# A change to a kernel

A Trainium2 kernel in raw Bass. Each change is traced through the code before it is run; then its result is given, and at the end why.

## The inputs

From the reference program:

~~~python
D_MODEL = 1024
BATCH = 1
SEQ = 512
DEPTH = 2
GRID_W = 64
CTX_LEN = 256
N_EVEN = (DEPTH + 1) // 2
N_ODD = DEPTH // 2
EPS = 1e-6
NA_HEADS = 8
NA_DH = 64
NA_W = NA_HEADS * NA_DH
NA_WIN_R = 8
NA_WIN_C = 16
DN_HEADS = 4
DN_DK = 128
DN_DV = 128
DN_QK_W = DN_HEADS * DN_DK
DN_W = DN_HEADS * DN_DV
DN_CONV_W = 2 * DN_QK_W + DN_W
DN_CONV = 5
DN_CHUNK = 64
MIX0_W = NA_W + DN_W
OFF_DN = 3 * NA_W
OFF_AB = OFF_DN + DN_CONV_W
OFF_Z = OFF_AB + 4 * DN_HEADS
IN0_W = OFF_Z + MIX0_W
HY_W = D_MODEL
HY_ORDER = 2
HY_DIRS = 2
HY_CONV = 3
HY_EMB = 33
HY_BANDS = (HY_EMB - 1) // 2
HY_FFN = 64
HY_TARGET = 1e-2
HY_DECAY_MIN = math.log(HY_TARGET) / 1.5
HY_DECAY_MAX = math.log(HY_TARGET) / 0.3
IN1_W = (HY_ORDER + 1) * HY_W + HY_W
N_MIXERS = 2
NORM_EPS = 1e-6
N_HEADS = 16
N_KV_HEADS = 4
HEAD_DIM = D_MODEL // N_HEADS
KV_GROUP = N_HEADS // N_KV_HEADS
Q_BLOCK = 128
ROPE_THETA = 10000.0
ROPE_PAIRS = HEAD_DIM // 4
RWKV_HEAD = 64
RWKV_HEADS = D_MODEL // RWKV_HEAD
def setup_inputs(seed=0):
    out = dict(first_inputs(seed))
    for name, value in second_inputs(seed + 1).items():
        if name != "x":
            out[name + "_2"] = value
    return out
def setup_inputs(seed=0):
    import zlib
    import numpy as np
    out = dict(_drawn_inputs(seed))
    spreads = {}
    factors = {'rwkv_k_k_2': 4.462, 'rwkv_ln_g_2': 4.603, 'rwkv_ln_b_2': 4.345}
    for name, (base, spread) in spreads.items():
        noise = np.random.default_rng([zlib.crc32(name.encode()), seed]).standard_normal(out[name].shape)
        drawn = base * np.exp(spread * noise) if base else spread * noise
        out[name] = jnp.asarray(drawn.astype(out[name].dtype))
    for name, factor in factors.items():
        out[name] = (out[name] * factor).astype(out[name].dtype)
    return out
~~~

## The kernel

This version passes the check below. Parts that the changes do not touch are left out, as marked.

~~~python
import math
from contextlib import ExitStack
import numpy as np
import concourse.bass as bass
from concourse import mybir
F32 = mybir.dt.float32
ALU = mybir.AluOpType
ACT = mybir.ActivationFunctionType
AX = mybir.AxisListType
ADD, SUB, MUL, MAX, MIN = ALU.add, ALU.subtract, ALU.mult, ALU.max, ALU.min
D = 1024
KT = 8
NX = 512
NC = 256
NT = NX + NC
RNG = ((0, NX), (NX, NC))
# ... lines 17 to 20 left out
MEM = 49100
class Sig:
    def __init__(self, sem, owner):
        self.sem, self.owner, self.n, self.count = sem, owner, 0, {}
    def up(self, *key, by=1):
        self.n += by
        self.count[key] = self.n
        if self.owner is not None:
            self.owner.last = (self.sem, self.n)
        return self.sem, by
    def at(self, *key):
        return self.sem, self.count.get(key, 0)
class Quiet:
    def then_inc(self, *_):
        return self
    def wait_ge(self, *_):
        return self
# ... lines 38 to 41 left out
    def activation(self, *_, **k):
        return self
    def tensor_tensor(self, *_, **k):
        return self
    def tensor_scalar(self, *_, **k):
        return self
    def scalar_tensor_tensor(self, *_, **k):
        return self
# ... lines 50 to 61 left out
    def dma_start(self, *_, **k):
        return self
# ... lines 64 to 66 left out
    def wait_ge(self, sem, value):
        assert value > 0 or isinstance(self.h, Quiet), (self.name, sem)
        if self.seen.get(id(sem), 0) < value:
            self.h.wait_ge(sem, value)
            self.seen[id(sem)] = value
# ... lines 72 to 74 left out
        self.mem = es.enter_context(nc.sbuf_tensor("mem", [128, MEM], F32))
# ... lines 76 to 90 left out
    def alloc(self, n):
        a = self.mem[:, self.top:self.top + n]
        self.top += n
        assert self.top <= MEM, self.top
        return a
    def a3(self, x, y):
        return self.alloc(x * y).rearrange("p (a b) -> p a b", b=y)
    def sig(self, name, owner=None):
        s = self.sigs.get(name)
        if s is None:
            s = self.sigs[name] = Sig(self.es.enter_context(self.nc.semaphore(name)), None)
        s.owner = self.eng[owner] if owner else None
        return s
    def fetch(self, view, src):
        self.ring.fetch(view, src)
    def take(self, view):
        return self.ring.take(view)
# ... lines 108 to 118 left out
        at, out = MEM - sum(sizes), []
# ... lines 120 to 124 left out
    def __init__(self, K, name, slots, tag=0):
        self.tag = tag
        self.K, self.name, self.slots, self.fetched, self.taken, self.spent_at = K, name, slots, 0, 0, {}
# ... lines 128 to 139 left out
        for sig, key in self.spent_at.get(n - m, ()):
            sp.wait_ge(*sig.at(*key))
        sp.h.dma_start(view(self.slots[self.slot(n)]), src).then_inc(*self.landed(n).up(self.tag, n, by=16))
    def take(self, view):
        n = self.taken
        self.taken += 1
        self.K.pe.wait_ge(*self.landed(n).at(self.tag, n))
        return n, view(self.slots[self.slot(n)])
# ... lines 148 to 168 left out
    for _ in weave(*streams):
# ... lines 170 to 214 left out
    P = np.zeros((128, 128))
# ... lines 216 to 229 left out
def C(K, n, j=None, w=128):
    o, n_ = CN[n]
    return K.cn[:, o:o + n_] if j is None else K.cn[:, o + j * w:o + (j + 1) * w]
def PVC(K, n, j=0, w=1):
    o, _ = PV[n]
# ... lines 235 to 237 left out
    o, _ = CN["eps"]
    return K.cn[:, o + i:o + i + 1]
def vacant(K, b):
    for sig, key in K.busy.get(b, ()):
        K.pe.wait_ge(*sig.at(*key))
def slabs(cols, mslab=2):
    nm = cols[1] // 128
    return [(cols[0] + m * 128, m, min(mslab, nm - m)) for m in range(0, nm, mslab)]
def linear_pe(K, tag, cols, act, ranges, banks, ev, beside=None, across=0):
    pe, lin, i = K.pe, K.sig("lin", "pe"), 0
    if across:
        (r0, rn), = ranges
# ... lines 250 to 274 left out
def linear_sp(K, w, cols, beside=None, tiles=2, skip=0):
    for c, m, n in slabs(cols)[skip:]:
        K.fetch(kn(n * 128), wsrc(w, c, n * 128))
        for _ in range(tiles if beside else 0):
            next(beside, None)
# ... lines 280 to 282 left out
        for ri, (r0, rn) in enumerate(ranges):
# ... lines 284 to 286 left out
ALL = tuple(range(8))
def setup(K):
    K.busy = {}
    K.cn = K.alloc(_cnn)
    K.pvt = K.alloc(_pvn)
    K.xall = K.alloc(KT * NT)
    K.xt = K.xall[:, 0:KT * NX].rearrange("p (k n) -> p k n", n=NX)
    K.xc = K.xall[:, KT * NX:KT * NT].rearrange("p (k n) -> p k n", n=NC)
    rows = K.alloc(1024)
    K.rows, K.rowmem = [rows[:, 0:512], rows[:, 512:1024]], rows[:, 0:512]
    K.csmem, K.spare = K.alloc(512), K.alloc(1)
    K.cs = {n: K.csmem[:, j * 256:j * 256 + 256].rearrange("p (a b) -> p a b", b=32) for j, n in enumerate(("c", "c2"))}
    K.mv = {n: K.a3(nt, 2) for n, (_, nt, _) in MODS.items()}
# ... lines 300 to 306 left out
    def act():
        for n in ("c", "c2"):
            K.act.wait_ge(*zero.at(n))
            K.act.h.activation(K.cs[n][:, :, 0:2], PVC(K, n, 0, 16).rearrange("p (a b) -> p a b", b=2), ACT.Silu).then_inc(*gate.up(n))
# ... lines 311 to 319 left out
def mod_stream(K, banks, bq, jobs, ring=None):
    ring = ring or K.ring
    if bq in banks:
        plan = [x for i in range(len(jobs)) for x in ((i, None), (None, i))]
    else:
        plan = [(i if i < len(jobs) else None, i - 1 if i else None) for i in range(len(jobs) + 1)]
# ... lines 326 to 328 left out
    bank = lambda i: banks[i % len(banks)]
# ... lines 330 to 367 left out
        for i, _ in plan:
# ... lines 369 to 376 left out
def modulated(K, name, i):
    return K.sig("mod_out", "dve").at(name, i * 8 + 4)
def scaled(K, name, i_sh, o):
    return (lambda k, ri: o[:, k, ri:ri + 1]), (lambda k, ri: K.mv[name][:, i_sh * 8 + k, ri:ri + 1])
def scales(K, name, i_sh, i_sc, g, o=None):
    mv, sc = K.mv[name], K.sig("scales", "dve")
# ... lines 383 to 389 left out
class Norm:
    def __init__(self, K, tag, src, ranges, ready, sq, acc, rs, banks, gain=None):
        self.K, self.tag, self.src, self.ready, self.sq, self.acc, self.rsb, self.banks = K, tag, src, ready, sq, acc, rs, banks
# ... lines 393 to 410 left out
        K, tag, sqs, pl, part = self.K, self.tag, self.sqs, self.pl, self.part
# ... lines 412 to 423 left out
    def sums(self):
        K, tag, sqs, sm, pl, part = self.K, self.tag, self.sqs, self.sm, self.pl, self.part
# ... lines 426 to 436 left out
        R = self.sets()[:len(self.R)]
# ... lines 438 to 443 left out
        K, tag = self.K, self.tag
        K.act.h.activation(q, ss, ACT.Ln, bias=E_(K, EPS6), scale=1.0 / D).then_inc(*self.rs.up(tag, *name, 0))
        K.act.wait_ge(*self.rs.at(tag, *name, 0))
        K.act.h.activation(q, q, ACT.Exp, scale=-0.5).then_inc(*self.rs.up(tag, *name, 1))
    def chain(self):
        K, tag, V, ml, q, r = self.K, self.tag, self.K.dve, self.ml, self.gain[3], self.rsb
# ... lines 450 to 460 left out
        r0, rn = self.R[ri][1]
        return self.rsb[:, r0:r0 + rn]
    def apply(self, dst, post, late=()):
        return apply_norm(self.K, self.tag, self.src, dst, [x for _, x in self.R], self.factors, post, late)
def apply_norm(K, tag, src, dst, ranges, factors, post, late, first=0):
    ml, out = K.sig("nrm_mul", "dve"), K.sig("nrm_out", "act")
    for sig, key in late:
        K.act.wait_ge(*sig.at(*key))
    for ri, (r0, rn) in sorted(enumerate(ranges), key=lambda x: x[0] != first):
# ... lines 470 to 482 left out
def XR(K, m, r0):
    return K.xt[:, m, :] if r0 == 0 else K.xc[:, m, :]
def residual(K, tag, name, gi, cols, ranges, banks, beside=None, ready=None):
    lin, ev = K.sig("lin", "pe"), K.sig("res", "dve")
    K.dve.wait_ge(*modulated(K, name, gi))
    for i, m, ri, r0, rn, p in linear_tiles(K, cols, ranges, banks):
# ... lines 489 to 493 left out
        K.dve.h.scalar_tensor_tensor(out=x, in0=p, scalar=K.mv[name][:, gi * 8 + m, ri:ri + 1], in1=x, op0=MUL, op1=ADD).then_inc(*ev.up(tag, i))
# ... lines 495 to 502 left out
    S = [m[:, i * 768:i * 768 + 768] for i in range(4)]
    return {"all": m, "S": [S[0:2], S[2:4]], "pt": [m[:, 3072:4608], m[:, 4608:6144]],
            "st": [[K.alloc(2) for _ in range(2)] for _ in range(4)]}
def attend(K, tag, pairs, R, ready, bias_in=None):
    jobs = [(p, t) for p in range(len(pairs)) for t in range(pairs[p].nqt)]
# ... lines 508 to 510 left out
    ex, pa, ov = (K.sig(f"at_{x}", "act") for x in ("exp", "copy2", "out"))
# ... lines 512 to 515 left out
    before = [sum(groups(j) for j in range(i)) for i in range(n)]
# ... lines 517 to 588 left out
        V = K.dve
# ... lines 590 to 635 left out
    def pool():
        for i in range(n):
            for o in range(2):
                w = R["S"][i % 2][o][:, 0:of(i).nt * 128]
                K.pool.wait_ge(*rc.at(tag, i, o))
                K.pool.h.tensor_scalar(w, w, stat(i, o, 1), None, MUL).then_inc(*nm.up(tag, i, o))
            yield
        yield
        yield
    first = [next(j for j in range(n) if jobs[j][0] == p) for p in range(len(pairs))]
# ... lines 646 to 648 left out
    I = K.ins
    mark0 = K.top
    K.id64 = K.alloc(64)
# ... lines 652 to 654 left out
    ot = K.a3(KT, NX)
# ... lines 656 to 658 left out
    mem = ot.rearrange("p k n -> p (k n)")
# ... lines 660 to 663 left out
    for _ in range(3):
# ... lines 665 to 674 left out
    K.top = mark1
    deltanet(K, ht, hap, ot)
    K.fence()
    K.top = mark1
    n = even_out(K, hap, ot)
    K.fence()
    K.top = mark0
    return n
def neighbourhood(K, ht, hap, ot):
    I, W = K.ins, K.ins["e_w_in"]
    qT, kT, vt = K.a3(4, NX), K.a3(4, NT), K.a3(6, 512)
    R = attention_memory(K)
# ... lines 687 to 690 left out
    lin, ea, ev = K.sig("lin", "pe"), K.sig("qk_copy", "act"), K.sig("v_copy", "dve")
# ... lines 692 to 694 left out
    col = lambda ap: ap.rearrange("p (c r) -> p c r", r=8)
# ... lines 696 to 710 left out
        for i, m, ri, r0, rn, p in linear_tiles(K, (0, 512), RNG[:1], ALL):
# ... lines 712 to 714 left out
        for i, m, ri, r0, rn, p in linear_tiles(K, (512, 512), RNG, ALL):
# ... lines 716 to 739 left out
    def result(p, ps):
        dst = by_col(ot[:, p, :])
        return [(dst[:, 8:64, :], col(ps[:, 0:448])), (dst[:, 0:8, :], col(ps[:, 448:512]))]
# ... lines 743 to 745 left out
    at_pe, at_dve, at_act, at_pool, first = attend(K, "na", pairs, R, [(ea, ("nk", 7)), (ev, ("nv", 11))], lambda p, o: (bad, (p, o)))
# ... lines 747 to 786 left out
def deltanet(K, ht, hap, ot):
    I, W = K.ins, K.ins["e_w_in"]
    qT, kT = K.a3(4, NX), K.a3(4, NT)
    kt, vt = K.a3(6, 512), K.a3(6, 512)
# ... lines 791 to 797 left out
    K.top = mark2
    delta_scan(K, ot, hap, qT, kT, kt, vt, G, BE, GC, EGC, E2, EGL)
def delta_inputs(K, ht, hap, qT, kT, kt, vt):
    W = K.ins["e_w_in"]
# ... lines 802 to 806 left out
    zero, lin, ones, tr = K.sig("dn_pad0", "pool"), K.sig("lin", "pe"), K.sig("dn_ones", "pe"), K.sig("dn_turn", "pe")
# ... lines 808 to 819 left out
    def pool():
        for i, s in enumerate(pad):
            K.pool.h.memset(s, 0.0).then_inc(*zero.up(i))
# ... lines 823 to 832 left out
    def sums(j):
        for ri, (r0, rn) in enumerate(ranges(j)):
            b = 4 + ri
            vacant(K, b)
            K.pe.wait_ge(*sil.at(j, 1))
            K.pe.h.matmul(K.ps[b][:, 0:rn], C(K, "ones"), sq[j % 3][:, r0:r0 + rn], start=True, stop=True).then_inc(*ones.up(j, ri))
            K.busy[b] = [(nrm, (j, ri))]
# ... lines 840 to 918 left out
def delta_gates(K, ht, G, BE, AB, T1, T2, ea, GC, EGC, GL, E2, EGL):
    W = K.ins["e_w_in"]
# ... lines 921 to 928 left out
        K.busy[4] = [(dv, ("ab",))]
# ... lines 930 to 941 left out
        K.act.h.activation(T2, T2, ACT.Exp, scale=-1.0).then_inc(*va.up("exp"))
        K.act.wait_ge(*va.at("exp"))
        K.act.h.activation(T2, T2, ACT.Ln, bias=E_(K, ONE)).then_inc(*va.up("ln"))
# ... lines 945 to 951 left out
        V = K.dve
# ... lines 953 to 977 left out
def delta_scan(K, ot, hap, qT, kT, kt, vt, G, BE, GC, EGC, E2, EGL):
    first = K.ring.fetched
# ... lines 980 to 987 left out
    S = K.rows
    gate, scl = K.sig("un_gate", "pool"), K.sig("un_scale", "pool")
    pr, ch = K.sig("un_prod", "pe"), K.sig("ch_prod", "pe")
# ... lines 991 to 995 left out
    on = lambda e: slice(64 * e, 64 * e + 64)
# ... lines 997 to 1010 left out
        K.busy[a] = [(ux, (d, i, "x"))] + ([(ex, (d, i, "qs"))] if x else [])
# ... lines 1012 to 1149 left out
    def product(bank, *terms):
        for h in range(4):
            ins = group(K.pe, K.ps[bank][:, HS[h]], [(l(h), r(h)) for l, r in terms])
        return ins
# ... lines 1154 to 1282 left out
    def pe():
        for h in range(4):
            vacant(K, h)
            K.pe.wait_ge(*sq.at(h, 0))
            K.pe.h.matmul(K.ps[h], C(K, "ones"), gm[h], start=True, stop=True).then_inc(*sm.up(h))
            K.busy[h] = [(sq, (h, 1))]
    def act():
        for sig, key in K.od_done:
            K.act.wait_ge(*sig.at(*key))
        for h in range(4):
            K.act.h.activation(gm[h], ot[:, 4 + h, :], ACT.Square).then_inc(*sq.up(h, 0))
        for h in range(4):
            K.act.wait_ge(*sm.at(h))
            K.act.h.activation(gm[h], K.ps[h], ACT.Ln, bias=E_(K, EPS6), scale=1.0 / 128).then_inc(*sq.up(h, 1))
            K.act.wait_ge(*sq.at(h, 1))
            K.act.h.activation(gm[h], gm[h], ACT.Exp, scale=-0.5).then_inc(*sq.up(h, 2))
    def dve():
        for h in range(4):
            K.dve.wait_ge(*sq.at(h, 2))
            K.dve.h.scalar_tensor_tensor(out=ot[:, 4 + h, :], in0=ot[:, 4 + h, :], scalar=PVC(K, "dn_g"), in1=gm[h], op0=MUL, op1=MUL).then_inc(*gn.up(h))
# ... lines 1303 to 1306 left out
def gate_and_out(K, tag, wz, zcols, wo, src, sil, mod, mods=None, banks=ALL, m0=0, ready=None):
    zs, zm, lin = K.sig("z_silu", "act"), K.sig("z_mul", "dve"), K.sig("lin", "pe")
# ... lines 1309 to 1313 left out
    def pe():
        linear_pe(K, tag + "z", zcols, hap, RNG[:1], banks, zs, m_pe)
        linear_pe(K, tag + "o", (0, 1024), gated, RNG[:1], banks, K.sig("res", "dve"), m_pe)
    def act():
        for i, m, ri, r0, rn, p in linear_tiles(K, zcols, RNG[:1], banks):
            K.act.wait_ge(*lin.at(tag + "z", i))
            if i >= 2:
                K.act.wait_ge(*zm.at(tag, m0 + i - 2))
            K.act.h.activation(sil[i % 2], p, ACT.Silu).then_inc(*zs.up(tag + "z", i))
    def dve():
        for i in range(8 - m0):
            K.dve.wait_ge(*zs.at(tag + "z", i))
            if ready:
                K.dve.wait_ge(*ready.at(i))
            K.dve.h.tensor_tensor(src[:, m0 + i, :], src[:, m0 + i, :], sil[i % 2], MUL).then_inc(*zm.up(tag, m0 + i))
            if m_dve:
                next(m_dve, None)
        if x_ready:
            K.dve.wait_ge(*x_ready[0].at(*x_ready[1]))
# ... lines 1333 to 1345 left out
def even_out(K, hap, ot):
    I = K.ins
# ... lines 1348 to 1363 left out
    done = residual(K, "eo", "e_mod_b", 2, (0, 1024), RNG[:1], ALL[:7], rest)
# ... lines 1365 to 1418 left out
    def pe(self, l):
        K = self.K
        vacant(K, l)
        for s in self.ld:
            K.pe.wait_ge(*s.at())
        if l:
            K.pe.wait_ge(*self.sa.at(0))
        K.pe.h.matmul(K.ps[l][0:64, :], self.w[l], self.src[l], start=True, stop=True).then_inc(*self.ff.up(l))
        K.busy[l] = [(self.sn, (l, 0))]
    def dve(self, l):
        K = self.K
        f, b = (PVC(K, f"{n}{l + 1}")[0:64, :] for n in "fb")
        K.dve.wait_ge(*self.ff.at(l))
        sine_dve(K, l, self.dst[l], K.ps[l][0:64, :], f, b, self.tmp[l])
    def act(self, l):
        self.K.act.wait_ge(*self.sn.at(l, 5))
        self.K.act.h.activation(self.dst[l], self.dst[l], ACT.Sin).then_inc(*self.sa.up(l))
def hyena(K, norm):
    I = K.ins
# ... lines 1438 to 1450 left out
    mix = long_convolutions(K, ht, yo, F, Fi, Fh, K.h2, xs, sq, hap, lf)
    K.act.wait_ge(*mix[0].at(*mix[1]))
    gate_and_out(K, "h", I["o_w_in"], (3072, 1024), I["o_w_out"], yo, sq, (hap, None))
    done = residual(K, "ho", "o_mod_b", 2, (0, 1024), RNG[:1], ALL)
# ... lines 1455 to 1467 left out
def long_convolutions(K, ht, yo, F, Fi, Fh, h2, xs, sq, hap, lf):
    I, wi = K.ins, K.ins["o_w_in"]
    G, Y = K.a3(8, 512), K.a3(8, 512)
# ... lines 1471 to 1475 left out
    half = [K.alloc(256) for _ in range(2)]
# ... lines 1477 to 1482 left out
    w3, ss, lin, gm, tu, fw, iv = (K.sig(n, "pe") for n in ("hy_w3", "hy_ss", "lin", "hy_G", "hy_turn", "hy_fwd", "hy_inv"))
# ... lines 1484 to 1491 left out
    order = {}
# ... lines 1493 to 1656 left out
    def dve():
        V = K.dve
        for it, hf, o in rounds:
# ... lines 1660 to 1684 left out
            for f in range(4):
                pa, pb = K.ps[2 * (f % 2)], K.ps[2 * (f % 2) + 1]
                gr, gi = G[:, f, :], G[:, 4 + f, :]
# ... lines 1688 to 1730 left out
class Seven:
    def __init__(self, K, tag, i, kt, w, mem, operand, out, bank):
        self.K, self.key, self.kt, self.w, self.operand, self.out, self.bank = K, (tag, i), kt, w, operand, out, bank
# ... lines 1734 to 1740 stand in the diff
    def take(self):
        self.n, s = self.K.take(lambda b: b[:, 0:self.kt * 512].rearrange("p (k n) -> p k n", n=256))
        s = s.rearrange("p (j h) n -> p j h n", h=2)
        self.a = lambda r, h: s[:, :, h - 1, r * 128 - 128:r * 128]
    def product(self, n):
        K, key = self.K, self.key
        vacant(K, self.bank[n])
        if n in (1, 2, 4):
            lhs = self.a(*{1: (1, 1), 2: (1, 2), 4: (2, 2)}[n])
        else:
            lhs = self.S[{5: 0, 6: 1, 7: 2, 3: 3}[n]]
            K.pe.wait_ge(*self.sm.at(key, n))
        group(K.pe, self.ps[n], ((lhs[:, j, :], self.operand(n, j)) for j in range(self.kt)), self.kt).then_inc(*self.pr.up(key, n))
        K.busy[self.bank[n]] = [(self.cp, (key,)) if n == 1 else (self.ou, (key, {2: "11", 3: "12", 4: "21", 5: "22", 6: "u2", 7: "u3"}[n]))]
        if n == 4:
            K.ring.spent(self.n, self.pr, key, 4)
    def sums(self):
# ... lines 1758 to 1765 stand in the diff
        P.h.tensor_tensor(S[1], S[0], a(1, 1), SUB).then_inc(*sm.up(key, 6))
        P.wait_ge(*sm.at(key, 6))
        P.h.tensor_tensor(S[3], a(1, 2), S[1], SUB).then_inc(*sm.up(key, 3))
    def first(self):
        K, key = self.K, self.key
        K.act.wait_ge(*self.pr.at(key, 1))
        if self.before:
            K.act.wait_ge(*self.ou.at(self.before, "u2"))
        K.act.h.activation(self.p1, self.ps[1], ACT.Copy).then_inc(*self.cp.up(key))
    def result(self, name):
# ... lines 1776 to 1780 left out
        if name == "12":
            V.wait_ge(*pr.at(key, 6))
            V.h.tensor_tensor(self.u2, self.p1, ps[6], ADD).then_inc(*ou.up(key, "u2"))
            V.wait_ge(*ou.at(key, "u2"))
            V.h.tensor_tensor(out["12"], self.u2, ps[5], ADD).then_inc(*ou.up(key, "u4"))
            V.wait_ge(*ou.at(key, "u4"))
            V.h.tensor_tensor(out["12"], out["12"], ps[3], ADD).then_inc(*ou.up(key, "12"))
        if name == "22":
            V.wait_ge(*pr.at(key, 7))
            V.h.tensor_tensor(self.u3, self.u2, ps[7], ADD).then_inc(*ou.up(key, "u3"))
            V.wait_ge(*ou.at(key, "u3"))
            V.h.tensor_tensor(out["22"], self.u3, ps[5], ADD).then_inc(*ou.up(key, "22"))
        if name == "21":
            V.wait_ge(*pr.at(key, 4))
            V.h.tensor_tensor(out["21"], self.u3, ps[4], ADD).then_inc(*ou.up(key, "21"))
SEVEN = (1, 2, 3, 5, 6, 7, 4)
# ... lines 1797 to 1802 stand in the diff
    name, tag = f"mod_b{l}", f"ff{l}"
    total = ranges[-1][0] + ranges[-1][1]
    w = total // 2
    ht = K.a3(KT, total)
    four = lambda: K.a3(4, w)
    ht1, ht2, ht4 = four(), four(), four()
    hd = {n: four() for n in (1, 2, 3, 4, 5, 6, 7)}
    mem = {"S": [K.alloc(2048) for _ in range(2)], "p1": [K.alloc(w) for _ in range(2)], "u2": K.alloc(w), "u3": K.alloc(w)}
    tmp = {n: K.alloc(w) for n in RESULTS}
    sg0 = K.top
    sg = {n: K.alloc(w) for n in RESULTS}
# ... lines 1814 to 1816 left out
    nrm, sv, pr = K.sig("nrm_out", "act"), K.sig("sv_out", "dve"), K.sig("sv_prod", "pe")
    tp, td = K.sig("ff_tpool", "pool"), K.sig("ff_tdve", "dve")
    sil, hid, res = K.sig("ff_silu", "act"), K.sig("ff_hid", "dve"), K.sig("res", "dve")
    half = lambda k, h: ht[:, k, h * w:h * w + w]
    def up_operand(n, j):
# ... lines 1822 to 1829 left out
        return {4: ht4[:, j, :], 5: ht1[:, j, :], 6: ht2[:, j, :], 7: half(2 * j, 1)}[n]
    def hidden_operand(c):
        def operand(n, j):
            if n in (1, 2, 3):
                K.pe.wait_ge(*hid.at(tag, c, j, {1: "11", 2: "21", 3: "22"}[n]))
            else:
                K.pe.wait_ge(*tp.at(tag, c, j, n))
            return hd[n][:, j, :]
        return operand
    chunks = [range(0, 4), range(4, 8), range(8, 11)]
    plan = []
    for c, pairs in enumerate(chunks):
# ... lines 1842 to 1857 stand in the diff
            if n == 1:
                u.take()
            u.product(n)
    def act():
        for i, (kind, c, j, m, u) in enumerate(units):
            if i != 1:
                u.first()
            if i == 0:
                units[1][4].first()
            if kind == "g":
                for n in RESULTS:
                    K.act.wait_ge(*sv.at(u.key, n))
                    K.act.h.activation(sg[n], sg[n], ACT.Silu).then_inc(*sil.up(tag, m, n))
    def sums():
# ... lines 1872 to 1881 left out
        for i, (kind, c, j, m, u) in enumerate(units):
            if i + 1 < len(units):
                units[i + 1][4].sums()
            if kind == "u":
                b11, b21, b22, t4, t1, t2, b12 = (hd[n][:, j, :] for n in (1, 2, 3, 4, 5, 6, 7))
# ... lines 1887 to 1890 left out
                P.h.tensor_tensor(t1, b12, b11, SUB).then_inc(*tp.up(tag, c, j, 5))
                P.wait_ge(*hid.at(tag, c, j, "22"))
                P.wait_ge(*tp.at(tag, c, j, 5))
                P.h.tensor_tensor(t2, b22, t1, SUB).then_inc(*tp.up(tag, c, j, 6))
                P.h.tensor_tensor(b12, b22, b12, SUB).then_inc(*tp.up(tag, c, j, 7))
# ... lines 1896 to 1908 stand in the diff
            V.wait_ge(*tp.at(tag, "h", j, 6))
            V.h.tensor_tensor(half(2 * j, 1), half(2 * j + 1, 1), half(2 * j, 1), SUB).then_inc(*td.up(tag, "h", j, 7))
            V.h.tensor_tensor(ht4[:, j, :], half(2 * j + 1, 0), ht2[:, j, :], SUB).then_inc(*td.up(tag, "h", j, 4))
        V.wait_ge(*modulated(K, name, 5))
        for i, (kind, c, j, m, u) in enumerate(units):
            if kind == "u" and c:
                V.wait_ge(*pr.at(last(c - 1).key, 4))
            for n in RESULTS:
                u.result(n)
                if kind == "u":
                    V.wait_ge(*sv.at(u.key, n))
                    V.wait_ge(*sil.at(tag, m, n))
# ... lines 1921 to 1927 stand in the diff
            if kind == "d":
                K.fetch(lambda b, n=j: b[:, 0:n * 512].rearrange("p (k n) -> p k n", n=256), wsrc(rows(c, j), m * 256, 256))
            else:
                K.fetch(kn(256), wsrc(wg if kind == "g" else wu, m * 256, 256))
    pe()
    act()
# ... lines 1934 to 1941 stand in the diff
    n.stats()
    K.fence()
    K.top = mark
    return n
def attention(K, nx, nc):
    I = K.ins
    mark1 = K.top
    ht = K.a3(KT, NT)
    ot = ht
    qT, kT, vt = K.a3(KT, NT), K.a3(2, NT), K.a3(6, 256)
    cos, sin = K.alloc(512), K.alloc(512)
    lr = [K.sig("ld_cos"), K.sig("ld_sin")]
    for s, dst, src in zip(lr, (cos, sin), ("cosT", "sinT")):
        K.act.h.dma_start(dst, I[src]).then_inc(*s.up(by=16))
# ... lines 1956 to 1971 left out
    R = attention_memory(K)
    pairs = []
    for p in range(8):
        for b, nt in ((0, 6), (512, 2)):
# ... lines 1976 to 1979 left out
            pairs.append(Pair(nt, nqt, lambda o, t, p=p, b=b: qT[64 * o:64 * o + 64, p, b + t * 128:b + t * 128 + 128], keys,
                              lambda o, t, k, p=p, b=b: vt[:, b // 128 + k, (p // 4 * 2 + o) * 64:(p // 4 * 2 + o) * 64 + 64],
# ... lines 1982 to 2000 stand in the diff
    K.fence()
    K.top = mark1
    return ffn(K, 0, RNG, n)
def attention_inputs(K, ht, qT, kT, vt, cos, sin, lr, hap):
    I = K.ins
    sq, rs, bb, cc = ([K.alloc(512) for _ in range(2)] for _ in range(4))
    lin, sm, rp = K.sig("lin", "pe"), K.sig("qk_sum", "pe"), K.sig("qk_rope", "pe")
    va, vc, rt, rc, ra = K.sig("qk_sq", "act"), K.sig("qk_nrm", "dve"), K.sig("qk_rot", "dve"), K.sig("qk_cos", "pool"), K.sig("qk_add", "pool")
    vcp = K.sig("v_copy", "dve")
    tiles = [(t, m, ri, r0, rn) for t, mt in (("q", 8), ("k", 2)) for m in range(mt) for ri, (r0, rn) in ((1, RNG[1]), (0, RNG[0]))]
# ... lines 2011 to 2085 left out
    def pool():
        K.pool.wait_ge(*lr[0].at())
        for i in range(1, n, 2):
            K.pool.wait_ge(*vc.at(i))
            if i >= 4:
                K.pool.wait_ge(*ra.at(i - 4))
            K.pool.h.tensor_tensor(cc[i // 2 % 2], bb[i // 2 % 2], cos, MUL).then_inc(*rc.up(i))
            K.pool.wait_ge(*rt.at(i))
            K.pool.wait_ge(*rc.at(i))
            K.pool.h.tensor_tensor(dst(i), dst(i), cc[i // 2 % 2], ADD).then_inc(*ra.up(i))
# ... lines 2096 to 2106 left out
def rwkv(K, norm):
# ... lines 2108 to 2118 left out
    lx, res = K.sig("ld_x"), K.sig("res", "dve")
    yo = K.yo
    K.ring.lend([(yo_done, (6,))], [(yo_done, (7,))], [(yo_done, (7,))])
    def ready(k, r0, rn):
# ... lines 2123 to 2125 left out
    wo = slabs((0, 1024))
# ... lines 2127 to 2131 left out
    done = residual(K, "ro", "mod_b1", 2, (0, 1024), RNG[:1], ALL)
# ... lines 2133 to 2137 left out
    n = ffn(K, 1, RNG[:1], n)
    ot = K.a3(KT, NX)
    n.apply(lambda k, r0, rn: ot[:, k, :], lambda k, ri, d: K.act.h.activation(d, d, ACT.Copy, scale=PVC(K, "final_g", k)))
    st = K.sig("st_out")
    for k in range(KT):
        K.sp.wait_ge(*K.sig("nrm_out", "act").at("m1", 0, k))
        K.sp.h.dma_start(K.ins["out"][:, k, :], ot[:, k, :]).then_inc(*st.up(k, by=16))
    K.sp.wait_ge(*st.at(KT - 1))
# ... lines 2146 to 2152 stand in the diff
    lin, out, sp_ = K.sig("lin", "pe"), K.sig("pj_out", "act"), K.sig("spill")
    st = [K.sig(f"st_rkv{i}") for i in range(4)]
    mixes = [mix1, K.xall.rearrange("p (k n) -> p k n", n=NT)]
# ... lines 2156 to 2162 stand in the diff
            e.wait_ge(*nrm.at("m0", ri, k))
            e.h.tensor_tensor(xx[:, k, a + 1:z - 1], u[:, k, a:z - 2], u[:, k, a + 2:z], ADD).then_inc(*sig.up(k, r0, 0))
            e.h.tensor_copy(xx[:, k, a:a + 1], u[:, k, a + 1:a + 2]).then_inc(*sig.up(k, r0, 1))
            e.h.tensor_copy(xx[:, k, z - 1:z], u[:, k, z - 2:z - 1]).then_inc(*sig.up(k, r0, 2))
    def lerp(n, k):
        _, j, _, _, rngs, _ = jobs[n]
        w = rngs[-1][0] + rngs[-1][1]
        K.dve.h.scalar_tensor_tensor(out=mixes[n % 2][:, k, 0:w], in0=xx[:, k, 0:w], scalar=PVC(K, "mix", j * 8 + k), in1=u[:, k, 0:w], op0=MUL, op1=ADD).then_inc(*lp.up(j, k))
    def normed(k, q):
        for ri, (r0, rn) in enumerate(RNG):
            K.dve.h.tensor_tensor(u[:, k, r0:r0 + rn], norm.src(k, r0, rn), q[ri], MUL).then_inc(*nml.up("m0", ri, k))
    def dve():
        q = [norm.factors(K.dve, ri) for ri in range(2)]
        normed(0, q)
        for k in range(KT):
            if k + 1 < KT:
                normed(k + 1, q)
            if k % 2 == 0:
                neighbours(K.dve, shd, k)
            K.dve.wait_ge(*(shp if k % 2 else shd).at(k, NX, 2))
            K.dve.h.scalar_tensor_tensor(out=xx[:, k, :], in0=xx[:, k, :], scalar=0.5, in1=u[:, k, :], op0=MUL, op1=SUB).then_inc(*shd.up("xx", k))
            K.dve.wait_ge(*shd.at("xx", k))
            lerp(0, k)
# ... lines 2186 to 2196 stand in the diff
            linear_pe(K, tag, (0, cols), mixed, rngs, ALL, out, across=0 if n else 3)
    def act():
        t = 0
        K.act.wait_ge(*tsc[0].at(*tsc[1]))
        for k in range(KT):
            for ri, (r0, rn) in enumerate(RNG):
# ... lines 2203 to 2209 stand in the diff
                    K.act.h.activation(to[0][:, r0:r0 + rn], p, to[1]).then_inc(*out.up(tag, i))
                    continue
# ... lines 2212 to 2220 stand in the diff
        for tag, j, w, cols, rngs, _ in jobs:
# ... lines 2222 to 2231 stand in the diff
        self.K, self.key, self.before, self.R, self.lane, self.d = K, key, before, R, lane, d
        self.lraw, self.np, self.n, self.id64 = lraw, np_, np_ * 128, id64
        self.mk, self.pr = K.sig(f"inv_mask{lane}", "pool"), K.sig(f"inv_prod{lane}", "pe")
# ... lines 2235 to 2277 left out
    def dve(self, b):
        K, key, n = self.K, self.key, self.np
        U = self.R["U"]
        K.dve.wait_ge(*self.pr.at(key, "t"))
        K.dve.h.tensor_tensor(m3(U[:, 0:self.n]), bm(self.id64, 2 * n), m3(K.ps[b + 1][:, 0:self.n]), SUB).then_inc(*self.u.up(key, 0))
        yield
        for l in range(1, 6):
            yield
            K.dve.wait_ge(*self.pr.at(key, "u", l))
            K.dve.wait_ge(*self.u.at(key, l - 1))
            K.dve.h.tensor_tensor(split(U, n), split(U, n), both(K, b, n), SUB).then_inc(*self.u.up(key, l))
            yield
    def act(self, b):
        K, key, n = self.K, self.key, self.np
        yield
        for l in range(1, 6):
            K.act.wait_ge(*self.pr.at(key, "v", l))
            K.act.h.activation(self.R["T"][:, 0:self.n], K.ps[b + 2][:, 0:self.n], ACT.Copy).then_inc(*self.cp.up(key, "T", l))
            K.act.wait_ge(*self.pr.at(key, "p", l))
            K.act.h.activation(split(self.R["P"], n), both(K, b, n), ACT.Copy).then_inc(*self.cp.up(key, "P", l))
            yield
            yield
    def done(self):
        return self.u, (self.key, 5)
# ... lines 2302 to 2331 left out
class Scan:
    def __init__(self, K, hw, ha, hg, id64):
# ... lines 2334 to 2348 left out
        for d in range(2):
            L = {"kr": sc(2 * NT), "kd": sc(NT), "b": sc(NT), "kk": sc(1024), "lr": sc(1024)}
# ... lines 2351 to 2489 left out
    def front_dve(self, hp):
# ... lines 2491 to 2508 left out
        for d in range(2):
            L = self.lane[d]
# ... lines 2511 to 2543 left out
    def front_pool(self, hp):
# ... lines 2545 to 2548 left out
        for d in range(2):
            L = self.lane[d]
# ... lines 2551 to 2569 left out
    def inverse(self, hp, d, x):
        K, L = self.K, self.lane[d]
        key, n = ("rw", hp, d, x), PAIRS[1 - x][1]
        before = ("rw", hp, d, 0) if x else ("rw", hp - 1, d, 1) if hp else None
        return Inverse64(K, key, before, L, d, d, m3(L["L"][:, 0:n * 128]), n, self.id64)
    def work_pe(self, hp, d):
        K, fd, fg, fa, wp, wa, wd = self.K, self.fd, self.fg, self.fa, self.wp, self.wa, self.wd
        L, P, b = self.lane[d], K.pe, 3 * d
        for x in range(2):
# ... lines 2579 to 2581 left out
            nb, rk = chunky(L["lr"], 0, 128), chunky(L["lr"], 0, 128, 64)
# ... lines 2583 to 2596 left out
            if x:
                keys = L["kr"].rearrange("p (a n) -> p a n", n=NT)
                P.wait_ge(*fd.at(hp, d, "rt"))
                wide = by_rows(K, b, "chunks", 128, 0, 128)
# ... lines 2601 to 2676 left out
    def work_dve(self, hp, d):
# ... lines 2678 to 2681 left out
        for x in range(2):
# ... lines 2683 to 2706 left out
            cols = slice(p0 * 128, p0 * 128 + w)
# ... lines 2708 to 2712 left out
            wide = wc[:, 2 * p0:2 * (p0 + n)].rearrange("p (i e) -> p e i", e=2).unsqueeze(3).broadcast_to([128, 2, n, 64])
# ... lines 2714 to 2840 left out
    def finish_pool(self, hp):
        K, wd, sg = self.K, self.wd, self.sg
        G = K.pool
# ... lines 2844 to 2864 left out
def col(v):
# ... lines 2866 to 2928 left out
def head_weights(i):
    o = np.zeros((8, 128, 384), np.float32)
    def cols(w):
# ... lines 2932 to 2954 left out
def kernel(**inputs):
# ... lines 2956 to 2963 left out
    spill = nc.dram_tensor("spill", (128, 8, 512), F32).ap()
# ... lines 2965 to 2970 left out
~~~

## The check

Each version is built for the chip and then run in the instruction-level simulator with its race detector on. The run must end, and the outputs must be finite and agree with the reference within bounds. A version can fail by a data race, a semaphore race, a deadlock, NaN or inf, wrong values, a read of memory that it has not written, or a refusal by the build. The simulator fills memory that was never written with NaN and refuses most reads of bytes that still belong to an earlier tile.

## Change 1, to the kernel above

~~~diff
--- before.py
+++ after.py
@@ -1734,7 +1734,8 @@
         p = i % 2
         self.ps = {n: K.ps[b][:, 0:w] for n, b in bank.items()}
         self.before = (tag, i - 2) if i >= 2 else None
-        self.S = [mem["S"][p][:, n * 512:n * 512 + kt * 128].rearrange("p (j n) -> p j n", n=128) for n in range(4)]
+        self.S_free = (tag, i - len(mem["S"])) if i >= len(mem["S"]) else None
+        self.S = [mem["S"][i % len(mem["S"])][:, n * 512:n * 512 + kt * 128].rearrange("p (j n) -> p j n", n=128) for n in range(4)]
         self.p1, self.u2, self.u3 = mem["p1"][p][:, 0:w], mem["u2"][:, 0:w], mem["u3"][:, 0:w]
         self.pr, self.sm = K.sig("sv_prod", "pe"), K.sig("sv_sum", "pool")
         self.cp, self.ou = K.sig("sv_first", "act"), K.sig("sv_out", "dve")
@@ -1758,8 +1759,8 @@
         K, key, S, P, sm = self.K, self.key, self.S, self.K.pool, self.sm
         a = self.a
         P.wait_ge(*K.ring.landed(self.n).at(K.ring.tag, self.n))
-        if self.before:
-            P.wait_ge(*self.pr.at(self.before, 4))
+        if self.S_free:
+            P.wait_ge(*self.pr.at(self.S_free, 7))
         P.h.tensor_tensor(S[0], a(2, 1), a(2, 2), ADD).then_inc(*sm.up(key, 5))
         P.h.tensor_tensor(S[2], a(1, 1), a(2, 1), SUB).then_inc(*sm.up(key, 7))
         P.wait_ge(*sm.at(key, 5))
@@ -1797,6 +1798,55 @@
 RESULTS = ("11", "12", "22", "21")
 def seven_order(n):
     return [(i, p) for p in (1, 2) for i in range(2)] + [(i, p) for i in range(2) for p in SEVEN[2:]] + [(i, p) for i in range(2, n) for p in SEVEN]
+def seven_banks(order, n):
+    bank = [{} for _ in range(n)]
+    for q, (i, p) in enumerate(order):
+        bank[i][p] = q % 8
+    return bank
+def halves(ranges):
+    w = (ranges[-1][0] + ranges[-1][1]) // 2
+    return [[(ri, max(h * w - r0, 0), max(r0 - h * w, 0), min(r0 + rn, h * w + w) - max(r0, h * w)) for ri, (r0, rn) in enumerate(ranges) if r0 < h * w + w and r0 + rn > h * w] for h in range(2)]
+def added(K, key, name, col, m, ranges, h, src):
+    res = K.sig("res", "dve")
+    for ri, x0, at, n in halves(ranges)[h]:
+        x = XR(K, m, ranges[ri][0])[:, x0:x0 + n]
+        K.dve.h.scalar_tensor_tensor(out=x, in0=src[:, at:at + n], scalar=K.mv[name][:, col + m, ri:ri + 1], in1=x, op0=MUL, op1=ADD).then_inc(*res.up(*key, m, h, ri))
+    res.count[(*key, m, h)] = res.n
+def added_last(*key):
+    return lambda K: (lambda ri, k: (K.sig("res", "dve"), (*key, k, 0 if k % 2 and ri == 0 else 1)))
+def out_by_sevens(K, tag, name, gi, w, ranges, operand, mem, out, turns, ready):
+    width = (ranges[-1][0] + ranges[-1][1]) // 2
+    order = seven_order(4)
+    units = [Seven(K, tag, i, 4, width, mem, operand, out, b) for i, b in enumerate(seven_banks(order, 4))]
+    sv = K.sig("sv_out", "dve")
+    def pe():
+        for i, n in order:
+            if n == 1:
+                units[i].take()
+            units[i].product(n)
+    def act():
+        for u in units:
+            u.first()
+    def pool():
+        units[0].sums()
+        turns()
+        for u in units[1:]:
+            u.sums()
+    def dve():
+        K.dve.wait_ge(*modulated(K, name, gi))
+        for sig, key in ready:
+            K.dve.wait_ge(*sig.at(*key))
+        for i, u in enumerate(units):
+            for n in RESULTS:
+                u.result(n)
+                K.dve.wait_ge(*sv.at(u.key, n))
+                added(K, (tag,), name, gi * 8, 2 * i + int(n[0]) - 1, ranges, int(n[1]) - 1, out[n])
+    pe()
+    act()
+    pool()
+    dve()
+    linear_sp(K, w, (0, 1024))
+    return added_last(tag)(K)
 def ffn(K, l, ranges, norm):
     I = K.ins
     mark = K.top
@@ -1842,16 +1892,13 @@
         plan += [(kind, c, j, m) for j, m in enumerate(pairs) for kind in "gu"]
         plan += [("d", c, len(pairs), m) for m in range(4)]
     order = seven_order(len(plan))
-    bank = [{} for _ in plan]
-    for q, (i, n) in enumerate(order):
-        bank[i][n] = q % 8
+    bank = seven_banks(order, len(plan))
     units = []
     for i, (kind, c, j, m) in enumerate(plan):
         kt, operand = (j, hidden_operand(c)) if kind == "d" else (4, up_operand)
         out = {"g": sg, "u": {"11": hd[1][:, j % 4, :], "12": hd[7][:, j % 4, :], "21": hd[2][:, j % 4, :], "22": hd[3][:, j % 4, :]}, "d": tmp}[kind]
         units.append((kind, c, j, m, Seven(K, tag, i, kt, w, mem, operand, out, bank[i])))
     last = lambda c: units[sum(2 * len(p) + 4 for p in chunks[:c + 1]) - 1][4]
-    spans = [[(ri, max(h * w - r0, 0), max(r0 - h * w, 0), min(r0 + rn, h * w + w) - max(r0, h * w)) for ri, (r0, rn) in enumerate(ranges) if r0 < h * w + w and r0 + rn > h * w] for h in range(2)]
     def pe():
         for i, n in order:
             u = units[i][4]
@@ -1896,13 +1943,6 @@
                 P.wait_ge(*hid.at(tag, c, j, "21"))
                 P.wait_ge(*tp.at(tag, c, j, 6))
                 P.h.tensor_tensor(t4, b21, t2, SUB).then_inc(*tp.up(tag, c, j, 4))
-    def added(u, c, m, r, h, src):
-        for ri, x0, at, n in spans[h]:
-            x = XR(K, 2 * m + r, ranges[ri][0])[:, x0:x0 + n]
-            if c:
-                K.dve.wait_ge(*res.at(tag, c - 1, 2 * m + r, h, ri))
-            K.dve.h.scalar_tensor_tensor(out=x, in0=src[:, at:at + n], scalar=K.mv[name][:, 40 + 2 * m + r, ri:ri + 1], in1=x, op0=MUL, op1=ADD).then_inc(*res.up(tag, c, 2 * m + r, h, ri))
-        res.count[(tag, c, 2 * m + r, h)] = res.n
     def dve():
         V = K.dve
         for j in range(4):
@@ -1921,7 +1961,10 @@
                     V.h.tensor_tensor(u.out[n], sg[n], u.out[n], MUL).then_inc(*hid.up(tag, c, j, n))
                 if kind == "d":
                     V.wait_ge(*sv.at(u.key, n))
-                    added(u, c, m, int(n[0]) - 1, int(n[1]) - 1, tmp[n])
+                    r, h = int(n[0]) - 1, int(n[1]) - 1
+                    if c:
+                        V.wait_ge(*res.at(tag, c - 1, 2 * m + r, h))
+                    added(K, (tag, c), name, 40, 2 * m + r, ranges, h, tmp[n])
     def sp():
         rows = lambda c, n: wd[c * 1024:c * 1024 + n * 256, :]
         for kind, c, j, m, u in units:
@@ -1934,8 +1977,7 @@
     sums()
     dve()
     sp()
-    def done(ri, k):
-        return res, (tag, 2, k, 0 if k % 2 and ri == 0 else 1)
+    done = added_last(tag, 2)(K)
     sgm = K.mem[:, sg0:sg0 + 2 * total]
     acc, rs = K.tail(total, total)
     n = Norm(K, f"m{l}", xt_ap(K), ranges, done, (sgm[:, 0:total], sgm[:, total:2 * total]), acc, rs, (0, 1))
@@ -1982,19 +2024,37 @@
                               lambda ps, p=p, b=b, nqt=nqt: [(ot[:, p, b:b + nqt * 128], ps[:, 0:nqt * 128])]))
     at_pe, at_dve, at_act, at_pool, _ = attend(K, "at", pairs, R, [])
     mod_pe, mod_dve, mod_sp = mod_stream(K, (7,), 7, mod_jobs(("mod_b0", 24, 48), ("mod_b1", 0, 48)))
-    res = K.sig("res", "dve")
     run(at_pe(), mod_pe())
     run(at_dve(), mod_dve())
     run(at_act())
     run(at_pool())
     run(mod_sp())
     ov = K.sig("at_out", "act")
-    def attended(k, r0, rn):
-        K.pe.wait_ge(*ov.at("at", 2 * k + (1 if r0 else 0)))
-        return ot[:, k, r0:r0 + rn]
-    linear_pe(K, "ao", (0, 1024), attended, RNG, ALL, res)
-    done = residual(K, "ao", "mod_b0", 2, (0, 1024), RNG, ALL, None, lambda k: (K.sig("nrm_out", "act"), ("f1", 0, k)))
-    linear_sp(K, I["wo"], (0, 1024))
+    four = [[qT.rearrange("p k n -> p (k n)")[:, 1536 * j + 384 * i:1536 * j + 384 * i + 384] for i in range(4)] for j in range(4)]
+    mem = {"S": [K.alloc(2048) for _ in range(2)], "p1": [four[0][3], four[1][3]], "u2": four[2][3], "u3": four[3][3]}
+    out = {n: K.alloc(384) for n in RESULTS}
+    tp = K.sig("ao_turn", "pool")
+    half = lambda k, h: ot[:, k, 384 * h:384 * h + 384]
+    def attended(n, j):
+        if n <= 3:
+            K.pe.wait_ge(*ov.at("at", 2 * (2 * j + (n > 1)) + (n == 3)))
+            return half(2 * j + (n > 1), n == 3)
+        K.pe.wait_ge(*tp.at(j, n))
+        return half(2 * j, 1) if n == 7 else four[j][{5: 0, 6: 1, 4: 2}[n]]
+    def turns():
+        P = K.pool
+        for j in range(4):
+            t1, t2, t4, _ = four[j]
+            a11, a12, a21, a22 = half(2 * j, 0), half(2 * j, 1), half(2 * j + 1, 0), half(2 * j + 1, 1)
+            for i in range(4):
+                P.wait_ge(*ov.at("at", 4 * j + i))
+            P.h.tensor_tensor(t1, a12, a11, SUB).then_inc(*tp.up(j, 5))
+            P.wait_ge(*tp.at(j, 5))
+            P.h.tensor_tensor(t2, a22, t1, SUB).then_inc(*tp.up(j, 6))
+            P.h.tensor_tensor(a12, a22, a12, SUB).then_inc(*tp.up(j, 7))
+            P.wait_ge(*tp.at(j, 6))
+            P.h.tensor_tensor(t4, a21, t2, SUB).then_inc(*tp.up(j, 4))
+    done = out_by_sevens(K, "ao", "mod_b0", 2, I["wo"], RNG, attended, mem, out, turns, [(K.sig("nrm_out", "act"), ("f1", 0, KT - 1))])
     *sq, acc, rs = K.tail(768, 768, 768, 768)
     n = Norm(K, "ff0", xt_ap(K), RNG, done, sq, acc, rs, (0, 1))
     n.stats()
@@ -2146,7 +2206,9 @@
 def rwkv_inputs(K, hw, ha, hg, norm):
     I = K.ins
     u, xx, mix1 = K.a3(KT, NT), K.a3(KT, NT), K.a3(KT, NT)
-    stage = [K.alloc(512) for _ in range(4)]
+    stage = K.alloc(3072)
+    t1, t2, t4 = K.a3(4, 384), K.a3(4, 384), K.a3(4, 384)
+    mem = {"S": [K.alloc(2048)], "p1": [r[:, 0:384] for r in K.rows], "u2": K.alloc(384), "u3": K.alloc(384)}
     A, B, tsc = scales(K, "mod_b1", 0, 1, "n1g1")
     nml, nrm, post = K.sig("nrm_mul", "dve"), K.sig("nrm_out", "act"), modulate(K, A, B)
     shd, shp, lp = K.sig("sh_dve", "dve"), K.sig("sh_pool", "pool"), K.sig("lerp", "dve")
@@ -2156,7 +2218,22 @@
     W = I["rwkv_wrkv_2"]
     jobs = [("rr", 0, W[0], 1024, RNG[:1], 0), ("rk", 2, W[1], 1024, RNG, 512), ("rv", 3, W[2], 1024, RNG, 1280),
             ("rw", 1, I["w1"], 128, RNG, (hw, ACT.Tanh)), ("ra", 4, I["a1"], 128, RNG, (ha, ACT.Copy)), ("rg", 5, I["g1"], 128, RNG[:1], (hg, ACT.Sigmoid))]
-    count = lambda job: job[3] // 128 * len(job[4])
+    sevens = ("rk", "rv")
+    order = seven_order(4)
+    half = lambda n, k, h: mixes[n % 2][:, k, 384 * h:384 * h + 384]
+    tp, pr, sv = K.sig("pj_turn", "pool"), K.sig("sv_prod", "pe"), K.sig("sv_out", "dve")
+    wide = [{n: stage[:, 1536 * p + 384 * i:1536 * p + 384 * i + 384] for i, n in enumerate(RESULTS)} for p in range(2)]
+    def operand(n, p, j):
+        _, mix, *_ = jobs[n]
+        if p <= 3:
+            K.pe.wait_ge(*lp.at(mix, 2 * j + (p > 1)))
+            return half(n, 2 * j + (p > 1), p == 3)
+        K.pe.wait_ge(*tp.at(n, j, p))
+        return half(n, 2 * j, 1) if p == 7 else {5: t1, 6: t2, 4: t4}[p][:, j, :]
+    units = {n: [Seven(K, jobs[n][0], i, 4, 384, mem, lambda p, j, n=n: operand(n, p, j), wide[i % 2], b) for i, b in enumerate(seven_banks(order, 4))] for n in (1, 2)}
+    def over(n):
+        tag, _, _, cols, rngs, _ = jobs[n]
+        return (pr, (units[n][3].key, 4)) if n in units else (lin, (tag, cols // 128 * len(rngs) - 1))
     def neighbours(e, sig, k):
         for ri, (r0, rn) in enumerate(RNG):
             a, z = r0, r0 + rn
@@ -2186,11 +2263,48 @@
         K.dve.wait_ge(*sp_.at())
         for n in range(1, 6):
             if n >= 2:
-                K.dve.wait_ge(*lin.at(jobs[n - 2][0], count(jobs[n - 2]) - 1))
+                sig, key = over(n - 2)
+                K.dve.wait_ge(*sig.at(*key))
             for k in range(KT):
                 lerp(n, k)
+            if n - 1 in units:
+                results(n - 1)
+    def results(n):
+        for i, unit in enumerate(units[n]):
+            for x, name in enumerate(RESULTS):
+                t = 8 + 16 * (n - 1) + 4 * i + x
+                for b in (4, 5, 6, 7) if t == 8 else (t - 8,) if t >= 16 else ():
+                    K.dve.wait_ge(*st[b % 4].at(b))
+                unit.result(name)
+    def pool():
+        for k in range(1, KT, 2):
+            neighbours(K.pool, shp, k)
+        P = K.pool
+        for n in units:
+            for i, unit in enumerate(units[n]):
+                unit.sums()
+                if i:
+                    continue
+                if n > 1:
+                    sig, key = over(n - 1)
+                    P.wait_ge(*sig.at(*key))
+                for j in range(4):
+                    P.wait_ge(*lp.at(jobs[n][1], 2 * j))
+                    P.h.tensor_tensor(t1[:, j, :], half(n, 2 * j, 1), half(n, 2 * j, 0), SUB).then_inc(*tp.up(n, j, 5))
+                    P.wait_ge(*tp.at(n, j, 5))
+                    P.wait_ge(*lp.at(jobs[n][1], 2 * j + 1))
+                    P.h.tensor_tensor(t2[:, j, :], half(n, 2 * j + 1, 1), t1[:, j, :], SUB).then_inc(*tp.up(n, j, 6))
+                    P.h.tensor_tensor(half(n, 2 * j, 1), half(n, 2 * j + 1, 1), half(n, 2 * j, 1), SUB).then_inc(*tp.up(n, j, 7))
+                    P.wait_ge(*tp.at(n, j, 6))
+                    P.h.tensor_tensor(t4[:, j, :], half(n, 2 * j + 1, 0), t2[:, j, :], SUB).then_inc(*tp.up(n, j, 4))
     def pe():
         for n, (tag, j, _, cols, rngs, _) in enumerate(jobs):
+            if n in units:
+                for i, p in order:
+                    if p == 1:
+                        units[n][i].take()
+                    units[n][i].product(p)
+                continue
             def mixed(k, r0, rn):
                 K.pe.wait_ge(*lp.at(j, k))
                 return mixes[n % 2][:, k, r0:r0 + rn]
@@ -2203,7 +2317,16 @@
                 K.act.wait_ge(*nml.at("m0", ri, k))
                 post(k, ri, u[:, k, r0:r0 + rn]).then_inc(*nrm.up("m0", ri, k))
         K.act.h.dma_start(K.spill, K.xt).then_inc(*sp_.up(by=16))
-        for tag, j, _, cols, rngs, to in jobs:
+        for n, (tag, j, _, cols, rngs, to) in enumerate(jobs):
+            if n in units:
+                for i, unit in enumerate(units[n]):
+                    unit.first()
+                    for x in RESULTS:
+                        K.act.wait_ge(*sv.at(unit.key, x))
+                        at = to + 384 * (int(x[1]) - 1)
+                        K.act.h.dma_start(K.rkv[2 * i + int(x[0]) - 1][:, at:at + 384], unit.out[x]).then_inc(*st[t % 4].up(t, by=16))
+                        t += 1
+                continue
             for i, m, ri, r0, rn, p in linear_tiles(K, (0, cols), rngs, ALL):
                 K.act.wait_ge(*lin.at(tag, i))
                 if cols == 128:
@@ -2212,9 +2335,10 @@
                 s = st[t % 4]
                 if t >= 4:
                     K.act.wait_ge(*s.at(t - 4))
-                K.act.h.activation(stage[t % 4][:, 0:rn], p, ACT.Copy).then_inc(*out.up(tag, i))
+                buf = stage[:, t % 4 * 512:t % 4 * 512 + rn]
+                K.act.h.activation(buf, p, ACT.Copy).then_inc(*out.up(tag, i))
                 K.act.wait_ge(*out.at(tag, i))
-                K.act.h.dma_start(K.rkv[m][:, to + r0:to + r0 + rn], stage[t % 4][:, 0:rn]).then_inc(*s.up(t, by=16))
+                K.act.h.dma_start(K.rkv[m][:, to + r0:to + r0 + rn], buf).then_inc(*s.up(t, by=16))
                 t += 1
         return t
     def sp(t):
@@ -2222,10 +2346,9 @@
             linear_sp(K, w, (0, cols))
         for i in range(t - 4, t):
             K.sp.wait_ge(*st[i % 4].at(i))
+    pe()
     dve()
-    for k in range(1, KT, 2):
-        neighbours(K.pool, shp, k)
-    pe()
+    pool()
     sp(act())
 class Inverse64:
     def __init__(self, K, key, before, R, lane, d, lraw, np_, id64):
~~~

### Trace

1. The hunks, in order.
 - `Seven.__init__`: S is indexed by `i % len(mem["S"])`, with a new `S_free`.
 - `Seven.sums`: Pool waits for product 7 of `S_free` instead of product 4 of `before`.
 - New helpers: `seven_banks`, `halves`, `added`, `added_last`, `out_by_sevens`.
 - `ffn`: uses those helpers.
 - `attention`: the output projection becomes four Seven units. Scratch lies in qT, with two S buffers, four outputs of 384 and semaphore `ao_turn`.
 - `rwkv_inputs`: stage becomes 3072 wide; t1, t2, t4 are new. `mem` holds ONE S buffer. Jobs rk and rv become Seven units, with changes in dve, pool, pe and act.

2. Is product 7 late enough to free S? `SEVEN = (1, 2, 3, 5, 6, 7, 4)` and S is read by `{5: 0, 6: 1, 7: 2, 3: 3}`. Product 4 reads the ring slab through `a(2, 2)`. Matmuls start and complete in program order, as the Trainium skill's TensorE page states, so product 7 follows 3, 5 and 6. Within one tag the new wait suffices.

3. The `ffn` hunks. `seven_banks` gives the same `q % 8`. In `ffn`, `added` loses its wait per ri; `V.wait_ge(*res.at(tag, c - 1, 2 * m + r, h))` replaces it, using the count written by `res.count[(*key, m, h)] = res.n` after the last ri. DVE increments one counter, so the later value covers both. For RNG, half 0 is x columns 0..383. Half 1 is 384..511 plus the 256 context columns, at source offset 128. `added_last` matches the old `done`: the odd-k, ri 0 exception names h = 0, while h = 1 gives the later count.

4. Attention scratch. `four[j]` starts at 1536j and covers qT pairs 2j and 2j+1, since each pair is 768 wide. Does Pool write t1 while a score matmul still reads qT? `turns` waits on `ov.at("at", 4j..4j+3)`, which are both ranges of those two pairs, and those outputs follow the scores. P1 lies in four[0][3] and four[1][3]; ACT writes it only after `pr` of product 1, behind all score matmuls in PE order. DVE's u2 and u3 also follow later PE products. These accesses are ordered.

5. Attention operands. Products 1, 2, 3 read a11, a21, a22. Pool overwrites a12 only after computing t1 from it, and product 7 reads a12 after `tp.at(j, 7)`. T2 waits for t1 and t4 waits for t2. With two S buffers, unit 2 waits for unit 0's product 7. This part closes.

6. Deadlock in rk? PE order is (0,1),(1,1),(0,2),(1,2), then unit 0's 3,5,6,7,4. At q = 8 bank 0 is needed, and unit 0's `first` frees it. At q = 9 bank 1 needs unit 1's `first`, which ACT reaches after unit 0's four results; of the products those need only unit 0's. DVE reaches `results(1)` after `lerp(2)`, which waits on rr's `lin`. No cycle appears.

7. Stage reuse. rr uses t = 0..7, rk uses t = 8..23 and rv uses t = 24..39. At t = 8 DVE waits for stores 4..7, and ACT had waited for 0..3 before overwriting them, so the 3072 columns are free. From t = 16 DVE waits on `t - 8`. Stores 8 and 12 both use `st[0]`, and the new ACT branch has no wait between them. Can the wait for 8 be met by increments of 12? The Trainium skill's DMA page says two DMAs in flight on one semaphore can fill the count, and completion is not FIFO per issuing engine. This is a real suspicion of a semaphore race; whether it is reported depends on how the check orders two stores from one queue, which the printed lines do not settle.

8. The single S buffer in rwkv. `mem = {"S": [K.alloc(2048)], ...}` is shared by the units of both n = 1 and n = 2. `S_free` is `(tag, i - 1)` for i = 1..3 and None for i = 0, and the tag is `jobs[n][0]`. For rk: unit 0 starts fresh; unit 1 waits for rk0's product 7; unit 2 for rk1's; unit 3 for rk2's. For rv unit 0, i = 0, so S_free is None although S still belongs to rk unit 3. What else could hold Pool back?

9. Pool's program at that point is rk3's `sums()`, `continue`, then n = 2, i = 0: `unit.sums()`. The wait `P.wait_ge(*sig.at(*key))` with `over(1)`, which is rk3's product 4, comes after `unit.sums()`. Inside `sums` the only entry wait is `K.ring.landed(self.n)`. Could landing imply rk3 finished? rk3's slab is the ring entry immediately before rv0's. The order takes two units before product 4 of the first spends its slab, so the ring needs at least two slots or ffn itself would hang. The fetch then waits for an entry no later than rk2. The slot count lies in lines left out, yet this bound does not need it. `linear_sp` adds no PE wait.

10. Followed on hardware: rk3's sums begin once rk2's product 7 is done and signal `sm` 5, 7, 6, 3. If rv0's slab has landed, Pool then issues `S[0] <- a(2, 1) + a(2, 2)`. PE may still be in rk2's product 4 or rk3's 1, 2, 3; rk3's product 5 reads S[0]. No semaphore orders that write after the read. S[1], S[2] and S[3] have the same exposure. This is a write against a TensorE read of the same SBUF bytes, with nothing between.

11. Remaining cross-tag buffers. P1 of rv0 has `before = None`, but ACT has by then waited on `sv` of all rk results. U2 and u3 are touched by DVE in queue order with waits on `ou`. T1, t2 and t4 for rv are guarded by `over(1)`. `lerp(3)` overwrites mixes[1] only after rk3's product 4. Only S lacks its guard. SBUF use in rwkv cannot be totalled from the printed allocations.

12. Weighing. Step 10's missing order is present on every schedule, since no wait links rk3's products 3, 5, 6, 7 to rv0's sums. Step 7's shared store semaphore comes earlier in time, but rests on how in-flight stores of one queue are treated. The forecast is a data race on S between Pool's rv unit 0 sums and PE's rk unit 3 products, with a semaphore race as the main alternative.

Verdict before the run: it fails with a data race (chance of passing: 6 in 100).

### Result

The version failed with a semaphore race.

~~~text
SemaphoreRace: DVE (I-15779) waits for semaphore $230 st_rkv0 >= 48, which can be met by Activation (I-16147) (incremented it to 48) and also by Activation (I-16157) (incremented it to 64): on hardware the wait may pass after either.
~~~

## Trying a fix

Step 7 found it: DVE's `st_rkv0 >= 48` is store 8, while store 12 raises the semaphore to 64 unordered. ACT must wait for `t - 4` before each seven-unit store. Step 10's unguarded S is mended too, by moving Pool's `over(n - 1)` wait before `unit.sums()`.

~~~diff
--- before.py
+++ after.py
@@ -2282,11 +2282,11 @@
         P = K.pool
         for n in units:
+            if n > 1:
+                sig, key = over(n - 1)
+                P.wait_ge(*sig.at(*key))
             for i, unit in enumerate(units[n]):
                 unit.sums()
                 if i:
                     continue
-                if n > 1:
-                    sig, key = over(n - 1)
-                    P.wait_ge(*sig.at(*key))
                 for j in range(4):
                     P.wait_ge(*lp.at(jobs[n][1], 2 * j))
@@ -2325,4 +2325,5 @@
                         K.act.wait_ge(*sv.at(unit.key, x))
                         at = to + 384 * (int(x[1]) - 1)
+                        K.act.wait_ge(*st[t % 4].at(t - 4))
                         K.act.h.dma_start(K.rkv[2 * i + int(x[0]) - 1][:, at:at + 384], unit.out[x]).then_inc(*st[t % 4].up(t, by=16))
                         t += 1
~~~

Each later increment of a store semaphore now follows the completion of the one before, so 64 cannot stand in for 48. Pool's first rv sums follow rk unit 3's last product, which needs nothing from rv, so no cycle appears. The patch allocates nothing. The main risk is a further fault in the new Seven paths or in left-out code that this first message hid. Chance of passing: 78 in 100.

The patched version passed the check.

The run confirms that with both hunks the check passes; it proves neither hunk alone, and the patched version was not run on a chip. The ACT wait cures the shared count, giving up the overlap of two stores on one `st` semaphore. One semaphore per stage buffer, eight in all, would also serve, if the waits of the rr branch and of `results` used the new index and SP at the end waited for the last eight stores; whether four more semaphores fit cannot be read from the printed lines. The Pool wait orders S, but rv unit 0's sums no longer overlap rk unit 3's product 4, though product 7 would be late enough.

## Why change 1 failed

The DMA page of the Trainium skill decides it: two DMAs in flight on one semaphore can fill each other's count. Before the change, `if t >= 4` with `K.act.wait_ge(*s.at(t - 4))` kept one store outstanding per semaphore; the new branch had no such wait.

A chip could be harmed: result 16 overwrites `wide[0]["11"]`, which store 8 may still be reading.

The trace in hindsight. Step 7 found the pair and cited the page that decides it, then left it open: "depends on how the check orders two stores from one queue, which the printed lines do not settle". The page settles it: completion is not FIFO per issuing engine, so sharing a queue does not order the two completions. The rr branch, with its unchanged `t - 4` wait, showed the spacing that the new branch lacked.

Step 12 granted that step 7's fault comes earlier in time, yet ranked it second. It is equally independent of schedule, since no wait anywhere separates the two stores.

The S overlap of steps 8 to 10 stands on the printed code, but no run reported it. The patched version closes it by placing the `over(n - 1)` wait before `unit.sums()`. The last sentence of step 3 is wrong for odd k: `RESULTS` puts "21" after "22", so there h = 0 gives the later count, which is why the exception names it; the match with the old `done` still holds.

To carry over. When stores rotate over a few semaphores and a change widens the buffer reuse distance (here from 4 to 8), check for every wait that each increment it does not count is ordered after that wait, or after the increments that it does count; a shared issuing queue gives neither order.
